# A change to a kernel

A Trainium2 kernel in raw Bass. Each change is traced through the code before it is run; then its result is given, and at the end why.

## The inputs

From the reference program:

~~~python
D_MODEL = 1024
BATCH = 1
SEQ = 512
DEPTH = 1
DEC_BATCH = 8
DEC_SEQ = 8
PAST_LEN = 256
PAGE_SIZE = 128
SSM_WIDTH = D_MODEL // 2
SSM_GROUP = 16
N_SSM_GROUPS = SSM_WIDTH // SSM_GROUP
SSM_STATE = 64
DT_MIN = 1e-3
DT_MAX = 1e-1
HEAD_DIM = 64
N_Q_HEADS = (D_MODEL // 2) // HEAD_DIM
N_KV_HEADS = 2
GQA = N_Q_HEADS // N_KV_HEADS
CMP_LEN = 32
CMP_STRIDE = 16
SLC_BLOCK = 64
TOP_N = 8
WINDOW = 512
Q_BLOCK = 128
NEG_INF = -1e30
FORCE_BONUS = 1e4
Q_W = N_Q_HEADS * HEAD_DIM
KV_W = 2 * N_KV_HEADS * HEAD_DIM
NSA_GATE_W = 3 * N_Q_HEADS
D_IN_PROJ = SSM_WIDTH + Q_W + 3 * KV_W + NSA_GATE_W + 2 * D_MODEL
N_EXPERT_GROUPS = 4
EXPERTS_PER_GROUP = 4
N_EXPERTS = N_EXPERT_GROUPS * EXPERTS_PER_GROUP
TOP_K_INNER = 2
D_FF_EXPERT = 256
MOE_CHUNK = 2048
PLE_DIM = 256
RMS_EPS = 1e-6
kernel_name = "hybrid_s5_nsa_hmoe_decode_step"
~~~

The reference program's inputs, by name, type and shape:

~~~text
x_prompt: float32 [1, 512, 1024]
x_sample: float32 [8, 8, 1024]
p_prompt: float32 [1, 1, 512, 256]
p_sample: float32 [1, 8, 8, 256]
cache_cmp_kv: float32 [1, 20, 128, 2, 2, 64]
cache_slc_kv: float32 [1, 20, 128, 2, 2, 64]
cache_win_kv: float32 [1, 8, 256, 2, 2, 64]
state_ssm: float32 [1, 8, 32, 64, 2]
page_table: int32 [8, 2]
norm1_g: float32 [1, 1024]
w_in: float32 [1, 1024, 3864]
ssm_lam_re: float32 [1, 32, 64]
ssm_lam_im: float32 [1, 32, 64]
ssm_log_dt: float32 [1, 32]
ssm_b_re: float32 [1, 32, 64, 16]
ssm_b_im: float32 [1, 32, 64, 16]
ssm_c_re: float32 [1, 32, 16, 64]
ssm_c_im: float32 [1, 32, 16, 64]
ssm_d: float32 [1, 512]
w_glu: float32 [1, 512, 512]
b_glu: float32 [1, 512]
cmp_pe: float32 [1, 2, 32, 64]
cmp_w1: float32 [1, 2, 32, 64, 64]
cmp_w2: float32 [1, 2, 64, 64]
w_ssm_out: float32 [1, 512, 1024]
w_nsa_out: float32 [1, 512, 1024]
w_o: float32 [1, 1024, 1024]
norm2_g: float32 [1, 1024]
w_route_group: float32 [1, 1024, 4]
b_route_group: float32 [1, 4]
w_route_expert: float32 [1, 1024, 16]
b_route_expert: float32 [1, 16]
w_exp_gate: float32 [1, 16, 1024, 256]
w_exp_up: float32 [1, 16, 1024, 256]
w_exp_down: float32 [1, 16, 256, 1024]
w_ple: float32 [1, 256, 1024]
w_ple_gate: float32 [1, 1024, 1024]
final_norm_g: float32 [1024]
~~~

## The kernel

This version passes the check below. Parts that the changes do not touch are left out, as marked.

~~~python
from contextlib import ExitStack
import math
import numpy as np
import concourse.bass as bass
from concourse import mybir
F32 = mybir.dt.float32
BF16 = mybir.dt.bfloat16
I32 = mybir.dt.int32
ALU = mybir.AluOpType
ACT = mybir.ActivationFunctionType
X = mybir.AxisListType.X
P = 128
D = 1024
KD = D // P
NP_, NSEQ, NDEC = 512, 8, 8
ROWS = NP_ + NSEQ * NDEC
# ... lines 17 to 20 left out
SSM_W, GRP, NG, NST = 512, 16, 32, 64
# ... lines 22 to 24 left out
NS = NG // 2
HD, NH, NKV, GQA = 64, 8, 2, 4
KVW = 256
COL_Q, COL_KV, COL_GA, COL_GB = 512, 1024, 1816, 2840
NKVG = 3 * KVW + 3 * NH
SCALE = HD ** -0.5
NEG = -1e30
CL, CS = 32, 16
# ... lines 33 to 35 left out
CJ_P = CT0 // CS
# ... lines 37 to 43 left out
RING = 6
GELU = ACT.Gelu_apprx_tanh
class Plan:
    def __init__(self):
        self.at, self.by, self.count, self.order = {}, {}, {}, []
    def add(self, key, engine):
        self.at[key] = len(self.order)
        self.order.append(key)
        self.count[engine] = self.count.get(engine, 0) + 1
        self.by[key] = (engine, self.count[engine])
    def done(self, key):
# ... lines 55 to 63 stand in the diff
ITEMS = attention_items()
GROUPS = []
for _i, _it in enumerate(ITEMS):
    if GROUPS and (ITEMS[GROUPS[-1][-1]][:3] == _it[:3]):
        GROUPS[-1].append(_i)
    else:
        GROUPS.append([_i])
# ... lines 71 to 89 stand in the diff
            steps.append(("turn", i - T_LAG))
        if 0 <= i - V_LAG < n:
            j = i - V_LAG
            steps.append(("value", j))
            if j == GROUPS[GROUP_OF[j]][-1]:
                steps.append(("gather", GROUP_OF[j]))
                if ITEMS[j][2] == 2:
                    late.append((i + O_LAG, GROUP_OF[j]))
# ... lines 98 to 103 stand in the diff
        for w in ("ga", "gb"):
            p.add((w, m, h), "act")
def gates_out(buf, n):
    return len(range(buf, n, 4))
def second_norm_steps():
    steps = []
# ... lines 110 to 119 left out
def embedding_steps():
    steps = [("product", NT - 1, 0), ("product", NT - 1, 1), ("turn", 0, 0)]
# ... lines 122 to 175 left out
    for what, i in attention_steps():
# ... lines 177 to 190 left out
    for what, t in second_norm_steps():
# ... lines 192 to 205 left out
    for what, t, c in embedding_steps():
# ... lines 207 to 214 left out
PLAN = make_plan()
# ... lines 216 to 222 left out
def build(nc, I, O):
# ... lines 224 to 234 left out
    with ExitStack() as ctx:
        def sem(name):
            return ctx.enter_context(nc.semaphore(name))
        def sb(name, shape, dt=F32, stack=ctx):
            return stack.enter_context(nc.sbuf_tensor(name, shape, dt))
        def flat(t):
            return (t if isinstance(t, bass.AP) else t[:]).rearrange("p a b -> p (a b)")
        ps = ctx.enter_context(nc.psum_tensor("ps", [P, 8, 512], F32))
        ident = sb("ident", [P, P])
        ident_b = sb("ident_b", [P, P], BF16)
        causal = sb("causal", [P, P], BF16)
# ... lines 246 to 258 left out
        hT = sb("hT", [P, KD, ROWS])
        gates = flat(hT).rearrange("p (m w n) -> p m w n", m=4, w=2)
        kv = sb("kv", [P, NT, NKVG])
        tgate = sb("tgate", [P, NT, 3 * NH])
        tgate_s = sb("tgate_s", [P, 4, 3])
        qg_t = sb("qg", [P, 2 * 4 * ROWS])
        qT = qg_t[:, 0:4 * ROWS].rearrange("p (g n) -> p g n", g=GQA)
# ... lines 266 to 304 left out
        with ExitStack() as late:
            onsaT = sb("onsaT", [P, 4, ROWS], stack=late)
            with ExitStack() as at:
                caches = sb("caches", [P, 2, NSEQ, 2, KVW], stack=at)
                kvct_t = sb("kvct", [P, 2 * CTOK], stack=at)
                kvct = kvct_t[:].rearrange("p (k n) -> p k n", k=2)
# ... lines 311 to 329 stand in the diff
                rs = sb("rs", [P, len(ITEMS)], stack=at)
                mx8 = sb("mx8", [P, NH], stack=at)
                rs8 = sb("rs8", [P, NH], stack=at)
                w8 = sb("w8", [P, 2, NH], stack=at)
                cm01 = sb("cm01", [P, 4, 32], stack=at)
                cmneg = sb("cmneg", [P, 4, 32], stack=at)
                csneg = sb("csneg", [P, 3, 32], stack=at)
# ... lines 337 to 343 stand in the diff
                mt = sb("mt", [P, 2, HALF], stack=fin_s)
                hn = sb("hn", [P, 2, D], stack=fin_s)
# ... lines 346 to 384 left out
        pe_done = sem("pe_done")
# ... lines 386 to 391 left out
        sq_done, rstd_done = sem("sum_squares"), sem("rstd_made")
# ... lines 393 to 399 stand in the diff
        gates_made, gd_out, gs_ld = sem("gates_made"), sem("gates_written"), sem("sample_gates_loaded")
        pt_ld = sem("page_table_loaded")
        w_cmp_zero, w2_ld, pe_ld, raw_ld = sem("w1_w2_zeroed"), sem("w2_loaded"), sem("embeddings_loaded"), [sem(f"raw_pages{i}") for i in range(NSEQ)]
        cache_ld = sem("caches_loaded")
# ... lines 404 to 410 stand in the diff
        lg_made, lg_exp = sem("logit_diffs"), sem("logit_exps")
# ... lines 412 to 427 left out
        def freed(key):
            last = PLAN.order[PLAN.at[key] - RING]
# ... lines 430 to 436 stand in the diff
            w_need[name] = (w_ld[i % NW], total[i % NW])
        def slot(name):
            return ring[W_AT[name] % NW]
        def wk(name, n, at=0, k=KD):
            return slot(name)[:, at:at + k * n].rearrange("p (k n) -> p k n", k=k)
# ... lines 442 to 445 left out
        def _(sp):
            xp = I["x_prompt"][0].rearrange("(t p) d -> p t d", p=P)
            xs = I["x_sample"].rearrange("s q d -> (s q) d")
            def rows(src, t, dst):
                a = src[0][:, t, :] if t < 4 else src[1]
                return sp.dma_start(dst[0:TILES[t], t, :], a)
            def load_weights(name):
# ... lines 453 to 456 left out
                def one(src, at, n, k=KD):
                    sp.dma_start(slot(name)[:, at:at + k * n].rearrange("p (k n) -> p k n", k=k),
                                 src.rearrange("(k p) n -> p k n", p=P)).then_inc(s, 16)
# ... lines 460 to 481 left out
                elif name[:3] == "w1k":
                    for h in range(NKV):
                        sp.dma_start(w1(int(name[3:]))[HD * h:HD * h + HD, :, HD * h:HD * h + HD],
                                     I["cmp_w1"][0][int(name[3:])].rearrange("i d e -> d i e")).then_inc(s, 16)
# ... lines 486 to 492 stand in the diff
                    one(w_in[:, COL_GB + at:COL_GB + at + 2 * P], 2048, 2 * P)
            for t in range(NT):
                rows((xp, xs), t, x_in).then_inc(x_ld[t], 16)
# ... lines 496 to 503 left out
            sp.wait_ge(*emptied(("kv", NT - 1, 1)))
            for n, (op, os) in enumerate(((o_cmp_p, o_cmp_s), (o_slc_p, o_slc_s), (o_win_p, None))):
                sp.dma_start(op[0, 0].rearrange("(t p) a h d -> p t (a h d)", p=P),
                             kv[:, 0:4, KVW * n:KVW * n + KVW]).then_inc(outs, 16)
                if os is not None:
                    sp.dma_start(os[0].rearrange("s q a h d -> (s q) (a h d)"),
                                 kv[0:64, 4, KVW * n:KVW * n + KVW]).then_inc(outs, 16)
# ... lines 511 to 572 left out
            load_weights("so")
            load_weights("no")
# ... lines 575 to 581 stand in the diff
                load_gates(m)
            sp.wait_ge(pe_done, PLAN.done(("o", len(GROUPS) - 1)))
            sp.wait_ge(*emptied(("o", len(GROUPS) - 1)))
            for t in range(NT):
                rows((xp, xs), t, x).then_inc(x_res, 16)
            sp.dma_start(w_rt[:, :, 0:4], I["w_route_group"][0].rearrange("(k p) n -> p k n", p=P)).then_inc(rt_ld, 16)
            sp.dma_start(w_rt[:, :, 4:20], I["w_route_expert"][0].rearrange("(k p) n -> p k n", p=P)).then_inc(rt_ld, 16)
            sp.dma_start(b_rt[:, 0:4], I["b_route_group"].broadcast_to([P, 4])).then_inc(rt_ld, 16)
            sp.dma_start(b_rt[:, 4:20], I["b_route_expert"].broadcast_to([P, 16])).then_inc(rt_ld, 16)
# ... lines 591 to 594 left out
            def load_gate_up(e, u):
                one = bass.ds(e, 1) if not isinstance(e, int) else slice(e, e + 1)
                sp.dma_start(wgu[:, u, :, :, :][:, 0], I["w_exp_gate"][0, one].rearrange("o (k p) n -> p (o k) n", p=P)).then_inc(gu_ld[u], 16)
                sp.dma_start(wgu[:, u, :, :, :][:, 1], I["w_exp_up"][0, one].rearrange("o (k p) n -> p (o k) n", p=P)).then_inc(gu_ld[u], 16)
            def load_down(e, u):
                one = bass.ds(e, 1) if not isinstance(e, int) else slice(e, e + 1)
# ... lines 601 to 635 left out
            for t in range(NT):
                sp.wait_ge(y_made, t + 1)
                dst = y_prompt[0][P * t:P * t + P, :] if t < 4 else ysm
# ... lines 639 to 641 left out
        def _(pool):
            count = [0]
            def link(ins):
                count[0] += 1
                ins.then_inc(pool_step, 1)
                pool.wait_ge(pool_step, count[0])
# ... lines 648 to 691 left out
            for n in range(NKV):
                lo, hi = HD * n, HD * (1 - n)
                for v in (w1(0), w1(1), w2):
                    pool.memset(v[lo:lo + HD, :, hi:hi + HD], 0.0).then_inc(w_cmp_zero, 1)
# ... lines 696 to 707 left out
            link(pool.iota(rowi[:, 0:1], [[0, 1]], base=0, channel_multiplier=1))
# ... lines 709 to 715 stand in the diff
                for par in range(2):
                    dstq = qpad[HD * k:HD * k + HD].rearrange("p (s two) n -> p s two n", two=2)[:, :, par,
# ... lines 718 to 723 stand in the diff
            pool.iota(row_f[:, 0], [[P, NT]], base=0, channel_multiplier=0, allow_small_or_imprecise_dtypes=True)
# ... lines 725 to 733 left out
            pool.wait_ge(pe_done, PLAN.done(("rt", NT - 1)))
            pool.wait_ge(*emptied(("first",)))
# ... lines 736 to 782 left out
        def _(pe):
# ... lines 784 to 787 left out
            def finish(ins):
                ins.then_inc(pe_done, 1)
            def product(out, pairs):
                for n, (a, b) in enumerate(pairs):
                    ins = pe.matmul(out, a, b, start=(n == 0), stop=(n == len(pairs) - 1))
                return ins
# ... lines 794 to 850 left out
            for i in range(8):
                o = begin(("k", i))
                for j in range(4):
                    s, lo = 4 * (i // 2) + j, 64 * (i % 2)
# ... lines 855 to 878 left out
            for i in range(8):
                o = begin(("y", i))
                for j in range(4):
                    s, lo = 4 * (i // 2) + j, 64 * (i % 2)
# ... lines 883 to 909 left out
            for i in range(10):
# ... lines 911 to 913 left out
                for u in range(2):
                    for k in range(2):
                        src = kv[:, 2 * i + u, P * k:P * k + P] if i < 2 else rawc[:, i - 2, u, P * k:P * k + P]
# ... lines 917 to 928 left out
            pe.wait_ge(w2_ld, 16 * NKV)
            pe.wait_ge(w_cmp_zero, 3 * NKV)
            for k in range(2):
                o = begin(("pre", k))
                pe.wait_ge(*w_need[f"w1k{k}"])
                finish(product(o[:, 0:NBLK], [(w1(k)[:, i], kvct[:, k, i:i + CS * (NBLK - 1) + 1:CS]) for i in range(CL)]))
            o = begin(("kc",))
# ... lines 936 to 944 stand in the diff
                if t < 3:
                    ins = pe.matmul(o[0:32, P * t:P * t + P], cx[:, 1, 1, j:j + 32], w2[:, 1], start=True, stop=True)
# ... lines 947 to 950 left out
            pe.wait_ge(consts, 2)
# ... lines 952 to 957 stand in the diff
                    o = begin(("kts", r, i))
                    pe.wait_ge(cache_ld, 16 * 17)
                    for j in range(4):
                        ins = pe.transpose(o[:, P * j:P * j + P], caches[:, r, 2 * i + j // 2, j % 2, 0:P], ident[:])
# ... lines 962 to 985 stand in the diff
                            pe.matmul(o[:, PAST:PAST + 64], qpad[:, 2 * b + u], kt[:, r - 1, NP_:ROWS], start=(u == 0), stop=False)
                        finish(pe.matmul(o[:, PAST:PAST + 64], ident_b[:], new_mask[:, b], start=False, stop=True))
                    else:
                        j = CJ_S + 2 * SJ * b
                        n = min(32, NBLK - j)
                        finish(product(o[:, 0:n], [(qpad[:, 2 * b + u], kc[:, j:j + n]) for u in range(2)]))
# ... lines 992 to 999 stand in the diff
                        at += n
                    finish(ins)
                elif what == "value":
                    g = GROUP_OF[i]
                    pe.wait_ge(*emptied(("t", i)))
                    if g >= 2 and i == GROUPS[g][0]:
                        pe.wait_ge(s_gath, g - 1)
# ... lines 1007 to 1019 stand in the diff
                    else:
                        ins = pe.matmul(o[:, 0:256].rearrange("p (a n) -> p a n", a=2), q[0:32, 0:P],
                                        vcs[0:32, b].unsqueeze(1).broadcast_to([32, 2, P]), start=True, stop=True)
# ... lines 1023 to 1036 stand in the diff
            for m in range(KD):
                for h in range(2):
# ... lines 1039 to 1043 left out
            pe.wait_ge(merged_made, 2 * KD)
# ... lines 1045 to 1168 left out
        def turn(eng, i, copy, take, empty):
            kind, b = ITEMS[i][0], ITEMS[i][1]
            o = take(("t", i))
            if i > V_LAG - T_LAG:
                eng.wait_ge(s_val, i - (V_LAG - T_LAG))
            q = pt[:, i % (V_LAG - T_LAG + 1)]
# ... lines 1175 to 1185 stand in the diff
                o = take(key + (k,))
# ... lines 1187 to 1193 left out
        def _(act):
            def col(ap, n):
                return ap.rearrange("(k p) -> p k", p=P)
            act.dma_start(g_cols[:, 0], col(I["norm1_g"][0], KD), allow_slow_non_contiguous=True).then_inc(gains_ld, 16)
            act.dma_start(g_cols[:, 1], col(I["norm2_g"][0], KD), allow_slow_non_contiguous=True).then_inc(gains_ld, 16)
            def take(key):
                act.wait_ge(pe_done, PLAN.done(key))
                return bank(key)
            def empty(ins):
                ins.then_inc(drained["act"], 1)
            def copy(key, dst, src):
                empty(act.activation(dst, src, ACT.Copy))
# ... lines 1206 to 1293 left out
            for m in range(4):
                for h in range(2):
                    o = take(("glu", m, h))
                    empty(act.activation(gluT[:, m, HALF * h:HALF * h + HALF], o[:, 0:HALF], ACT.Tanh,
                                         bias=stat[:, 3, m:m + 1], scale=0.5))
# ... lines 1299 to 1310 left out
            copy(None, kt[:, :, NP_:ROWS], o[:, 0:P].rearrange("p (r n) -> p r n", r=2))
# ... lines 1312 to 1318 stand in the diff
                    o = take(("s", i))
                    n = sum(item_keys(ITEMS[i]))
# ... lines 1321 to 1329 stand in the diff
                elif what == "cached":
# ... lines 1331 to 1334 left out
            for t in range(NT):
                p = TILES[t]
                act.wait_ge(*emptied(("wo", t, 1)))
                if t == 0:
                    act.wait_ge(pe_done, PLAN.done(("bb", KD - 1, 1)))
                act.activation(junk[0:p, 0:D], x[0:p, t], ACT.Square, accum_out=stat[0:p, 0, t:t + 1]).then_inc(sq_done, 1)
                act.wait_ge(sq_done, NT + t + 1)
            def take_product(t, c):
                if t >= 3:
                    act.wait_ge(pe_done, PLAN.done(("h2T", t, 1)))
# ... lines 1345 to 1413 left out
        def _(dve):
            count = [0]
            def link(ins):
                count[0] += 1
                ins.then_inc(dve_step, 1)
                dve.wait_ge(dve_step, count[0])
            def tt(out, a, b, op):
                return dve.tensor_tensor(out, a, b, op)
# ... lines 1422 to 1424 left out
            def empty(ins):
                ins.then_inc(drained["dve"], 1)
# ... lines 1427 to 1439 left out
            lr, li, dt, er, an, kk, ra, rb, mg, sn, cs, den, t0, t1, cr, ci, a1 = (sm[:, j] for j in range(17))
# ... lines 1441 to 1497 left out
            sc = [P, NS, GRP]
# ... lines 1499 to 1579 left out
            dve.wait_ge(masks, 1)
# ... lines 1581 to 1589 left out
            tt(new_mask[:], nmk[:, 1], nmk[:, 2], ALU.add).then_inc(row_masks, 1)
# ... lines 1591 to 1594 left out
            for k in range(2):
                o = take(("pre", k))
# ... lines 1597 to 1631 stand in the diff
                            dve.wait_ge(*emptied(("s", i - 3)))
# ... lines 1633 to 1635 left out
                        dve.tensor_reduce(nm[:, i:i + 1], sct[:, 0:32], axis=X, op=ALU.max, negate=True).then_inc(s_max, 1)
                elif what == "turn" and i % 2:
                    turn(dve, i, lambda d, s: dve.tensor_copy(d, s), take, empty)
                elif what == "gather":
                    g = i
                    last = GROUPS[g][-1]
                    kind, b, r, h = ITEMS[last]
# ... lines 1643 to 1695 stand in the diff
                    cut = slice(HALF * h, HALF * h + HALF)
# ... lines 1697 to 1868 left out
def kernel(**inputs):
# ... lines 1870 to 1872 left out
    arrays, ins, outs = {}, {}, []
# ... lines 1874 to 1876 left out
        ins[name] = nc.dram_tensor(f"in_{name}", a.shape, mybir.dt.from_np(a.dtype), kind="ExternalInput").ap()
    for i, shape in enumerate(_OUTS):
        outs.append(nc.dram_tensor(f"out_{i}", shape, F32, kind="ExternalOutput").ap())
# ... lines 1880 to 1882 left out
~~~

## The check

Each version is built for the chip and then run in the instruction-level simulator with its race detector on. The run must end, and the outputs must be finite and agree with the reference within bounds. A version can fail by a data race, a semaphore race, a deadlock, NaN or inf, wrong values, a read of memory that it has not written, or a refusal by the build. The simulator fills memory that was never written with NaN and refuses most reads of bytes that still belong to an earlier tile.

## Change 1, to the kernel above

~~~diff
--- before.py
+++ after.py
@@ -55,9 +55,6 @@
         return self.at[key] + 1
 def attention_items():
     items = []
-    for b in range(4):
-        items += [("c", b, 0, 0)]
-        items += [("p", b, r, h) for r in (1, 2) for h in range(NH)]
     for t in range(NSEQ // 2):
         items += [("sc", t, 0, 0), ("s", t, 1, 0), ("s", t, 2, 0)]
     return items
@@ -71,19 +68,11 @@
 GROUP_OF = {i: g for g, m in enumerate(GROUPS) for i in m}
 T_LAG, V_LAG, O_LAG = 3, 5, 2
 def item_keys(it):
-    kind, b = it[0], it[1]
-    if kind == "p":
-        return [128] * (b + 1)
-    if kind == "c":
-        return [128, 128]
-    return [32] if kind == "sc" else [128, 128, 64]
+    return [32] if it[0] == "sc" else [128, 128, 64]
 def attention_steps():
-    steps, late = [], []
+    steps, late = [("cached", i) for i in range(8)], []
     n = len(ITEMS)
-    first = [it[0] for it in ITEMS].index("sc")
     for i in range(n + V_LAG + O_LAG):
-        if 0 <= i - (first - 8) < 8:
-            steps.append(("cached", i - (first - 8)))
         if i < n:
             steps.append(("score", i))
         if 0 <= i - T_LAG < n:
@@ -98,6 +87,48 @@
         if late and late[0][0] == i:
             steps.append(("out", late.pop(0)[1]))
     return steps
+UNITS = [(b, r, half) for b in range(4) for r in (1, 2) for half in range(2)]
+U_LAG, PBUFS, PTS = 2, 3, 6
+def unit_chunks(u):
+    b, r, half = UNITS[u]
+    return (["c"] if r == 1 else []) + list(range(b + 1))
+def prompt_steps():
+    steps = []
+    for i in range(len(UNITS) + U_LAG):
+        if i < len(UNITS):
+            b, r, half = UNITS[i]
+            if (r, half) == (1, 0):
+                steps.append(("cs", b, 0))
+            steps.append(("s", i, 0))
+            if (r, half) == (1, 0):
+                steps.append(("cw", b, 0))
+        v = i - U_LAG
+        if v >= 0:
+            chunks = unit_chunks(v)
+            for k, c in enumerate(chunks):
+                steps.append(("t", v, c))
+                if k:
+                    steps.append(("v", v, chunks[k - 1]))
+            steps.append(("v", v, chunks[-1]))
+            if UNITS[v][1:] == (2, 1):
+                steps.append(("o", UNITS[v][0], 0))
+        if i < len(UNITS):
+            steps.append(("w", i, 0))
+    return steps
+PROMPT = prompt_steps()
+SLOT_OF, TURN_OF, TAKEN_BY = {}, {}, {}
+for _w, _i, _c in PROMPT:
+    if _w == "cs":
+        SLOT_OF["c", _i] = len(SLOT_OF)
+    elif _w == "s":
+        for _k in range(2):
+            SLOT_OF["s", _i, _k] = len(SLOT_OF)
+    elif _w == "t":
+        TURN_OF[_i, _c] = len(TURN_OF)
+        _e = "act" if _c == 3 else "dve"
+        TAKEN_BY[_i, _c] = (_e, 1 + sum(_x == _e for _x, _ in TAKEN_BY.values()))
+N_SLOTS, N_TURNS = len(SLOT_OF), len(TURN_OF)
+N_TAKEN = {e: sum(x == e for x, _ in TAKEN_BY.values()) for e in ("act", "dve")}
 KD_A = 3
 def gate_jobs(p, m):
     for h in range(2):
@@ -311,19 +342,24 @@
                 kts = kvct_t[:, 0:2 * NSEQ * PAST].rearrange("p (r s n) -> p r s n", r=2, s=NSEQ)
                 pe_r = flat(hT)[0:2 * CL, 4096:4096 + 2 * HD].rearrange("p (u d) -> p u d", u=2)
                 w2 = flat(hT)[:, 4224:4224 + 2 * P].rearrange("p (k e) -> p k e", k=2)
-                cxr = sb("cxr", [P, 4, 32], stack=at)
                 rawc = flat(hT)[:, 0:NSEQ * 2 * KVW].rearrange("p (s u n) -> p s u n", s=NSEQ, u=2)
                 cx = sb("cx", [P, 2, 2, NBLK], stack=at)
                 cc = sb("cc", [P, 2], stack=at)
                 kc = sb("kc", [P, NBLK], stack=at)
-                vcbd = sb("vcbd", [P, NKV, GQA, HD], stack=at)
+                kcbd = sb("kcbd", [P, NKV, 32], stack=at)
+                vcp = sb("vcp", [32, P], stack=at)
                 vcs = sb("vcs", [32, 4, P], stack=at)
                 kt = sb("kt", [P, 2, ROWS], stack=at)
                 qpad = sb("qpad", [P, NSEQ, P], stack=at)
-                pb = sb("pb", [P, T_LAG + 1, 512], stack=at)
-                pt = sb("pt", [P, V_LAG - T_LAG + 1, 512], stack=at)
-                ob = sb("ob", [P, 2, 512], stack=at)
-                tmp_o = sb("tmp_o", [P, 512], stack=at)
+                work = sb("work", [P, 10, 512], stack=at)
+                probs = [flat(hT)[:, 0:2048], flat(hT)[:, 2048:4096], flat(work[:, 0:4])]
+                ptp = work[:, 4:10]
+                pb, pt, ob, tmp_o = work[:, 0:4], work[:, 4:7], work[:, 7:9], work[:, 9]
+                pc = sb("pc", [P, 256], stack=at)
+                nm_p = sb("nm_p", [P, N_SLOTS, 2], stack=at)
+                rs_p = sb("rs_p", [P, N_SLOTS, 2], stack=at)
+                w_p = sb("w_p", [P, len(UNITS), 2, 2], stack=at)
+                w_c = sb("w_c", [P, NH], stack=at)
                 sct = sb("sct", [P, 256], stack=at)
                 osd = sb("osd", [P, 2, 2, HD], stack=at)
                 nm = sb("nm", [P, len(ITEMS)], stack=at)
@@ -337,7 +373,7 @@
                 sel4 = sb("sel4", [P, 4], stack=at)
                 rowi = sb("rowi", [P, 3], I32, stack=at)
                 rowf = sb("rowf", [P, 4], stack=at)
-                nmk = pb[:].rearrange("p i n -> p (i n)")[:, 0:3 * 4 * 64].rearrange("p (i j n) -> p i j n", i=3, j=4)
+                nmk = flat(work[:, 0:4])[:, 0:3 * 4 * 64].rearrange("p (i j n) -> p i j n", i=3, j=4)
             with ExitStack() as fin_s:
                 merged = sb("merged", [P, KD, ROWS], stack=fin_s)
                 x = sb("x", [P, NT, D], stack=fin_s)
@@ -393,7 +429,6 @@
         u_out, uc_ld, k_out, w_toep = sem("u_written"), sem("u_by_chunks"), [sem(f"taps_written{u}") for u in range(2)], sem("toeplitz_loaded")
         dt_done, angles, trig = sem("dt_made"), sem("angles_made"), sem("sin_cos_made")
         powers, v_made, g_made = sem("powers_made"), sem("v_made"), sem("g_made")
-        half_done = sem("first_kv_head_done")
         ucg_made = sem("u_by_groups")
         w_zero, ud_made, walked, y_gelu = sem("toeplitz_zeroed"), sem("skip_made"), sem("states_walked"), sem("y_activated")
         glu_made, fin_out, outs = sem("glu_made"), sem("states_written"), sem("outputs_written")
@@ -404,7 +439,11 @@
         cmp_g = sem("cmp_gelu")
         masks, row_masks, qpad_made = sem("masks_made"), sem("row_masks_made"), sem("qpad_made")
         bglu_half, si_made = sem("glu_bias_halved"), sem("silu_made")
-        s_max, s_prob, s_val, s_gath = sem("score_max"), sem("probabilities"), sem("values_done"), sem("values_taken")
+        s_max, s_val, s_gath = sem("score_max"), sem("values_done"), sem("values_taken")
+        pr_scores, pr_max, pr_exp, pr_wts = sem("prompt_scores"), sem("prompt_max"), sem("prompt_exp"), sem("prompt_weights")
+        pr_scaled, pc_ready, pr_turned, pr_values = sem("prompt_scaled"), sem("compressed_scaled"), sem("prompt_turned"), sem("prompt_values")
+        pr_took = {"dve": sem("prompt_taken_dve"), "act": sem("prompt_taken_act")}
+        pr_taken = sem("prompt_out_taken")
         osd_made = sem("sample_outputs")
         merged_made = sem("merged_made")
         x_res, hn_made = sem("x_reloaded"), sem("hn_made")
@@ -430,7 +469,7 @@
             return drained[PLAN.by[last][0]], PLAN.by[last][1]
         def emptied(key):
             return drained[PLAN.by[key][0]], PLAN.by[key][1]
-        w_parts = {"g%d" % i: 2 for i in range(KD // 2)} | {"q": KD * NKV, "w1k0": NKV, "w1k1": NKV}
+        w_parts = {"g%d" % i: 2 for i in range(KD // 2)} | {"q": KD * NKV, "w1k0": NKV, "w1k1": NKV, "no": NKV}
         w_need, total = {}, [0] * NW
         for i, (name, _) in enumerate(WEIGHTS):
             total[i % NW] += 16 * w_parts.get(name, 1)
@@ -486,7 +525,9 @@
                 elif name == "so":
                     one(I["w_ssm_out"][0], 0, D, 4)
                 elif name == "no":
-                    one(I["w_nsa_out"][0], 0, D, 4)
+                    for h in range(NKV):
+                        sp.dma_start(wk("no", D, 0, 4)[HD * h:HD * h + HD],
+                                     I["w_nsa_out"][0].rearrange("(h m d) n -> h d m n", h=NKV, m=GQA)[h]).then_inc(s, 16)
                 else:
                     at = 2 * P * int(name[1:])
                     one(w_in[:, COL_GA + at:COL_GA + at + 2 * P], 0, 2 * P)
@@ -575,7 +616,7 @@
             load_weights("wo0")
             def load_gates(m):
                 sp.dma_start(gates[:, m % 4], tg_dram[m]).then_inc(tg_ld[m % 4], 16)
-            sp.wait_ge(pe_done, PLAN.done(("vcs",)))
+            sp.wait_ge(pr_turned, N_TURNS)
             for b in range(4):
                 sp.wait_ge(tg_out[b], 16 * gates_out(b, 2 * KD))
             for m in range(4):
@@ -709,7 +750,7 @@
             link(pool.iota(csneg[:, 0, :], [[1, 32]], base=0, channel_multiplier=0, allow_small_or_imprecise_dtypes=True))
             pool.iota(nmk[:, 0], [[-16, 4], [1, 64]], base=0, channel_multiplier=0,
                       allow_small_or_imprecise_dtypes=True).then_inc(masks, 1)
-            pool.memset(vcbd[:], 0.0).then_inc(masks, 1)
+            pool.memset(kcbd[:], 0.0).then_inc(masks, 1)
             link(pool.memset(qpad[:], 0.0))
             pool.wait_ge(*emptied(("q", 3, 1)))
             for k in range(NKV):
@@ -718,6 +759,13 @@
                                 64 * par + 32 * k:64 * par + 32 * k + 32].rearrange("p s (g q) -> p s g q", g=GQA)
                     srcq = qT[HD * k:HD * k + HD, :, NP_:ROWS].rearrange("p g (s two q) -> p s two g q", two=2, q=NDEC)[:, :, par]
                     pool.tensor_copy(dstq, srcq).then_inc(qpad_made, 1)
+            for what, i, _ in PROMPT:
+                if what == "w":
+                    n = P * (UNITS[i][0] + 1)
+                    p4 = probs[i % PBUFS][:, 0:4 * n].rearrange("p (h n) -> p h n", h=4)
+                    pool.wait_ge(pr_wts, i + 1)
+                    pool.tensor_tensor(p4, p4, w_p[:, i].rearrange("p a b -> p (a b)").unsqueeze(2).broadcast_to([P, 4, n]), ALU.mult
+                                       ).then_inc(pr_scaled, 1)
             pool.wait_ge(pe_done, PLAN.done(("o", len(GROUPS) - 1)))
             pool.wait_ge(*emptied(("o", len(GROUPS) - 1)))
             pool.iota(slot_no[:], [[1, P]], base=1, channel_multiplier=0, allow_small_or_imprecise_dtypes=True)
@@ -936,9 +984,8 @@
             pe.wait_ge(cmp_g, 1)
             finish(pe.matmul(o[:, 0:NBLK], w2[:, 0], cx[:, 0, 1], start=True, stop=True))
             o = begin(("vcp",))
-            pe.wait_ge(cmp_g, 3)
-            finish(pe.matmul(o[:, 0:P], cxr[:].rearrange("p g j -> p (g j)"), w2[:, 1],
-                             start=True, stop=True))
+            pe.wait_ge(cmp_g, 2)
+            finish(pe.matmul(o[0:32, 0:P], cx[:, 1, 1, CJ_P:CJ_P + 32], w2[:, 1], start=True, stop=True))
             o = begin(("vcs",))
             for t in range(4):
                 j = CJ_S + 2 * SJ * t
@@ -952,6 +999,73 @@
             pe.wait_ge(row_masks, 1)
             pe.wait_ge(qpad_made, 4)
             pe.wait_ge(*emptied(("vcs",)))
+            for what, i, c in PROMPT:
+                if what == "cs":
+                    at = SLOT_OF["c", i]
+                    if at >= 2:
+                        pe.wait_ge(pr_exp, at - 1)
+                    for m in range(GQA):
+                        ins = pe.matmul(ps[:, 2 * (at % 2), 64 * m:64 * m + 64], qT[:, m, P * i:P * i + P],
+                                        kcbd[:].rearrange("p k j -> p (k j)"), start=True, stop=True)
+                    ins.then_inc(pr_scores, 1)
+                elif what == "s":
+                    b, r, half = UNITS[i]
+                    n = P * (b + 1)
+                    for k in range(2):
+                        at = SLOT_OF["s", i, k]
+                        if at >= 2:
+                            pe.wait_ge(pr_exp, at - 1)
+                        for kh in range(NKV):
+                            pe.matmul(ps[:, 2 * (at % 2) + kh, n - P:n], ident_b[:], causal[:], start=True, stop=False,
+                                      skip_group_check=True)
+                    for k in range(2):
+                        at = SLOT_OF["s", i, k]
+                        for kh in range(NKV):
+                            lo = HD * kh
+                            ins = pe.matmul(ps[:, 2 * (at % 2) + kh, 0:n], qT[lo:lo + HD, 2 * half + k, P * b:P * b + P],
+                                            kt[lo:lo + HD, r - 1, 0:n], start=False, stop=True, skip_group_check=True)
+                        ins.then_inc(pr_scores, 1)
+                elif what == "t":
+                    at = TURN_OF[i, c]
+                    if at >= 2:
+                        last = [k for k in TURN_OF if TURN_OF[k] == at - 2][0]
+                        pe.wait_ge(pr_took[TAKEN_BY[last][0]], TAKEN_BY[last][1])
+                    b, r, half = UNITS[i]
+                    n = P * (b + 1)
+                    if c == "c":
+                        pe.wait_ge(pc_ready, b + 1)
+                    else:
+                        pe.wait_ge(pr_scaled, i + 1)
+                    for kh in range(NKV):
+                        for k in range(2):
+                            to = P * (2 * kh + k)
+                            if c == "c":
+                                src = 32 * (2 * (2 * half + k) + kh)
+                                ins = pe.transpose(ps[0:32, 4 + at % 2, to:to + P], pc[:, src:src + 32], ident[:])
+                            else:
+                                src = (2 * k + kh) * n + P * c
+                                ins = pe.transpose(ps[:, 4 + at % 2, to:to + P], probs[i % PBUFS][:, src:src + P], ident[:])
+                    ins.then_inc(pr_turned, 1)
+                elif what == "v":
+                    at = TURN_OF[i, c]
+                    pe.wait_ge(pr_took[TAKEN_BY[i, c][0]], TAKEN_BY[i, c][1])
+                    b, r, half = UNITS[i]
+                    first = (r, half) == (1, 0) and c == "c"
+                    if first and b >= 2:
+                        pe.wait_ge(pr_taken, b - 1)
+                    vcol = KVW * r + P
+                    rows = 32 if c == "c" else P
+                    for kh in range(NKV):
+                        lo = HD * kh
+                        v = vcp[0:32, lo:lo + HD] if c == "c" else kv[:, c, vcol + lo:vcol + lo + HD]
+                        ins = pe.matmul(ps[lo:lo + HD, 6 + b % 2, 256 * half:256 * half + 256], v,
+                                        ptp[0:rows, at % PTS, 256 * kh:256 * kh + 256], start=first, stop=(r == 2 and c == b),
+                                        skip_group_check=True)
+                    ins.then_inc(pr_values, 1)
+            pe.wait_ge(pr_exp, N_SLOTS)
+            for eng in ("act", "dve"):
+                pe.wait_ge(pr_took[eng], N_TAKEN[eng])
+            pe.wait_ge(pr_taken, 4)
             for what, i in attention_steps():
                 if what == "cached":
                     r, i = i // 4, i % 4
@@ -962,24 +1076,9 @@
                     finish(ins)
                     continue
                 kind, b, r, h = ITEMS[i] if what in ("score", "turn", "value") else ITEMS[GROUPS[i][0]]
-                kh, m = h // GQA, h % GQA
-                lo = HD * kh
                 if what == "score":
                     o = begin(("s", i))
-                    if kind == "p":
-                        n = P * (b + 1)
-                        pe.matmul(o[:, 0:n], qT[lo:lo + HD, m, P * b:P * b + P], kt[lo:lo + HD, r - 1, 0:n], start=True, stop=False)
-                        finish(pe.matmul(o[:, n - P:n], ident_b[:], causal[:], start=False, stop=True))
-                    elif kind == "c":
-                        for hh in range(NH):
-                            if hh == GQA:
-                                ins.then_inc(half_done, 1)
-                                pe.wait_ge(half_done, b + 1)
-                            l = HD * (hh // GQA)
-                            ins = pe.matmul(o[:, 32 * hh:32 * hh + 32], qT[l:l + HD, hh % GQA, P * b:P * b + P],
-                                            kc[l:l + HD, CJ_P:CJ_P + 32], start=True, stop=True)
-                        finish(ins)
-                    elif kind == "s":
+                    if kind == "s":
                         pe.wait_ge(*emptied(("kts", 1, 3)))
                         product(o[:, 0:PAST], [(qpad[:, 2 * b + u], kts[:, r - 1, 2 * b + u]) for u in range(2)])
                         for u in range(2):
@@ -992,8 +1091,6 @@
                 elif what == "turn":
                     o = begin(("t", i))
                     pe.wait_ge(*emptied(("s", i)))
-                    if kind == "c":
-                        pe.wait_ge(s_prob, b + 1)
                     at = 0
                     for c, n in enumerate(item_keys(ITEMS[i])):
                         ins = pe.transpose(o[0:n, P * c:P * c + P], pb[:, i % (T_LAG + 1), at:at + n], ident[:])
@@ -1007,13 +1104,7 @@
                     o = ps[:, RING + g % 2, :]
                     vcol = KVW * r + P
                     q = pt[:, i % (V_LAG - T_LAG + 1)]
-                    if kind == "p":
-                        ins = product(o[:, HD * h:HD * h + HD],
-                                      [(q[:, P * c:P * c + P], kv[:, c, vcol + lo:vcol + lo + HD]) for c in range(b + 1)])
-                    elif kind == "c":
-                        for k in range(NKV):
-                            ins = pe.matmul(o[:, 256 * k:256 * k + 256], q[:, P * k:P * k + P], vcbd[:, k], start=True, stop=True)
-                    elif kind == "s":
+                    if kind == "s":
                         ins = product(o[:, 0:256].rearrange("p (a n) -> p a n", a=2),
                                       [(q[:, P * c:P * c + P], caches[:, r - 1, 2 * b:2 * b + 2, c, P:KVW]) for c in range(2)]
                                       + [(q[0:64, 256:384], kv[0:64, 4, vcol:vcol + P].unsqueeze(1).broadcast_to([64, 2, P]))])
@@ -1023,14 +1114,8 @@
                     ins.then_inc(s_val, 1)
                 elif what == "out":
                     o = begin(("o", i))
-                    if b < 4 and kind == "p":
-                        pe.wait_ge(s_gath, i + 1)
-                        pe.wait_ge(osd_made, b + 1)
-                        for k in range(4):
-                            ins = pe.transpose(o[:, P * k:P * k + P], ob[:, b % 2, P * k:P * k + P], ident[:])
-                    else:
-                        pe.wait_ge(osd_made, 4 + b + 1)
-                        ins = pe.transpose(o[:, 0:P], osd[:, b % 2], ident[:])
+                    pe.wait_ge(osd_made, b + 1)
+                    ins = pe.transpose(o[:, 0:P], osd[:, b % 2], ident[:])
                     finish(ins)
             pe.wait_ge(*emptied(("o", len(GROUPS) - 1)))
             pe.wait_ge(glu_made, 8)
@@ -1175,11 +1260,15 @@
             if kind == "s":
                 copy(q[:, 0:256], o[:, 0:256])
                 empty(copy(q[0:64, 256:384], o[0:64, 256:384]))
-            elif kind == "sc":
+            else:
                 empty(copy(q[0:32, 0:P], o[0:32, 0:P]))
-            else:
-                n = P * len(item_keys(ITEMS[i]))
-                empty(copy(q[:, 0:n], o[:, 0:n]))
+        def turned_probs(eng, i, c, copy):
+            at = TURN_OF[i, c]
+            rows = 32 if c == "c" else P
+            eng.wait_ge(pr_turned, at + 1)
+            if at >= PTS:
+                eng.wait_ge(pr_values, at - PTS + 1)
+            copy(ptp[0:rows, at % PTS], ps[0:rows, 4 + at % 2, :]).then_inc(pr_took[TAKEN_BY[i, c][0]], 1)
         def turned_norm(dve, t, key, which, take, empty):
             p = TILES[t]
             for k in range(2):
@@ -1312,7 +1401,25 @@
             for k in range(2):
                 act.wait_ge(*emptied(("pre", k)))
                 act.activation(cx[:, k, 1], cx[:, k, 0], GELU).then_inc(cmp_g, 1)
-            act.activation(cxr[:], cx[:, 1, 0, CJ_P:CJ_P + 32].unsqueeze(1).broadcast_to([P, 4, 32]), GELU).then_inc(cmp_g, 1)
+            for what, i, c in PROMPT:
+                if what == "cs":
+                    act.wait_ge(pr_max, SLOT_OF["c", i] + 1)
+                    if i:
+                        act.wait_ge(pr_turned, TURN_OF[4 * i - 3, "c"] + 1)
+                    act.activation(pc[:], sct[:], ACT.Exp).then_inc(pr_exp, 1)
+                elif what == "s":
+                    n = P * (UNITS[i][0] + 1)
+                    if i >= PBUFS:
+                        act.wait_ge(pr_turned, TURN_OF[i - PBUFS, unit_chunks(i - PBUFS)[-1]] + 1)
+                    for k in range(2):
+                        at = SLOT_OF["s", i, k]
+                        act.wait_ge(pr_max, at + 1)
+                        for kh in range(NKV):
+                            ins = act.activation(probs[i % PBUFS][:, (2 * k + kh) * n:(2 * k + kh) * n + n], ps[:, 2 * (at % 2) + kh, 0:n],
+                                                 ACT.Exp, bias=nm_p[:, at, kh:kh + 1], accum_out=rs_p[:, at, kh:kh + 1])
+                        ins.then_inc(pr_exp, 1)
+                elif what == "t" and TAKEN_BY[i, c][0] == "act":
+                    turned_probs(act, i, c, lambda d, v: act.activation(d, v, ACT.Copy))
             for what, i in attention_steps():
                 if what == "score":
                     kind = ITEMS[i][0]
@@ -1321,9 +1428,7 @@
                     if i > T_LAG:
                         act.wait_ge(pe_done, PLAN.done(("t", i - T_LAG - 1)))
                     act.wait_ge(s_max, i + 1)
-                    if kind == "c":
-                        empty(act.activation(pb[:, i % (T_LAG + 1), 0:n], sct[:, 0:n], ACT.Exp))
-                    elif kind == "sc":
+                    if kind == "sc":
                         empty(act.activation(pb[:, i % (T_LAG + 1), 0:n], sct[:, 0:n], ACT.Exp, bias=nm[:, i:i + 1], accum_out=rs[:, i:i + 1]))
                     else:
                         empty(act.activation(pb[:, i % (T_LAG + 1), 0:n], o[:, 0:n], ACT.Exp, bias=nm[:, i:i + 1], accum_out=rs[:, i:i + 1]))
@@ -1597,35 +1702,63 @@
                 link(dve.tensor_copy(cc[:, k:k + 1], o[:, 0:1]))
                 empty(dve.tensor_scalar(cx[:, k, 0], o[:, 0:NBLK], cc[:, k:k + 1], None, ALU.add))
             o = take(("kc",))
+            dve.wait_ge(masks, 2)
+            for k in range(NKV):
+                dve.tensor_copy(kcbd[HD * k:HD * k + HD, k], o[HD * k:HD * k + HD, CJ_P:CJ_P + 32])
             empty(dve.tensor_copy(kc[:], o[:, 0:NBLK]))
             o = take(("vcp",))
-            dve.wait_ge(masks, 2)
-            for g in range(4):
-                ins = dve.tensor_copy(vcbd[32 * g:32 * g + 32, :, g], o[32 * g:32 * g + 32, 0:P].rearrange("p (k n) -> p k n", k=NKV))
-            empty(ins)
+            empty(dve.tensor_copy(vcp[:], o[0:32, 0:P]))
             o = take(("vcs",))
             link(dve.memset(vcs[:], 0.0))
             dve.tensor_copy(vcs[:, 0:3], o[0:32, 0:3 * P].rearrange("p (t n) -> p t n", t=3))
             empty(dve.tensor_copy(vcs[0:31, 3], o[0:31, 3 * P:4 * P]))
             dve.wait_ge(gs_ld, 16 * 16)
             dve.wait_ge(gates_made, NT + 2)
+            h8 = [P, NH, 32]
+            sv = sct[:].rearrange("p (h j) -> p h j", h=NH)
+            pv = pc[:].rearrange("p (h j) -> p h j", h=NH)
+            def gates_of(b, r):
+                return tgate[:, b].rearrange("p (k m r) -> p r m k", k=NKV, m=GQA)[:, r]
+            for what, i, c in PROMPT:
+                if what == "cs":
+                    at = SLOT_OF["c", i]
+                    dve.wait_ge(pr_scores, at + 1)
+                    v = ps[:, 2 * (at % 2), 0:256].rearrange("p (h j) -> p h j", h=NH)
+                    link(tt(sv, v, cmneg[:, i:i + 1].broadcast_to(h8), ALU.add))
+                    link(dve.tensor_reduce(mx8[:], sv, axis=X, op=ALU.max))
+                    tt(sv, sv, mx8[:].unsqueeze(2).broadcast_to(h8), ALU.subtract).then_inc(pr_max, 1)
+                elif what == "s":
+                    n = P * (UNITS[i][0] + 1)
+                    for k in range(2):
+                        at = SLOT_OF["s", i, k]
+                        dve.wait_ge(pr_scores, at + 1)
+                        dve.tensor_reduce(nm_p[:, at], ps[:, 2 * (at % 2):2 * (at % 2) + 2, 0:n], axis=X, op=ALU.max, negate=True
+                                          ).then_inc(pr_max, 1)
+                elif what == "cw":
+                    dve.wait_ge(pr_exp, SLOT_OF["c", i] + 1)
+                    link(dve.tensor_reduce(rs8[:], pv, axis=X, op=ALU.add))
+                    link(tt(pv, pv, cm01[:, i:i + 1].broadcast_to(h8), ALU.mult))
+                    link(dve.reciprocal(w_c[:], rs8[:]))
+                    link(tt(w_c[:].rearrange("p (m k) -> p m k", k=NKV), w_c[:].rearrange("p (m k) -> p m k", k=NKV), gates_of(i, 0), ALU.mult))
+                    tt(pv, pv, w_c[:].unsqueeze(2).broadcast_to(h8), ALU.mult).then_inc(pc_ready, 1)
+                elif what == "w":
+                    b, r, half = UNITS[i]
+                    at = SLOT_OF["s", i, 0]
+                    dve.wait_ge(pr_exp, at + 2)
+                    link(dve.reciprocal(w_p[:, i], rs_p[:, at:at + 2]))
+                    tt(w_p[:, i], w_p[:, i], gates_of(b, r)[:, 2 * half:2 * half + 2], ALU.mult).then_inc(pr_wts, 1)
+                elif what == "t" and TAKEN_BY[i, c][0] == "dve":
+                    turned_probs(dve, i, c, lambda d, v: dve.tensor_copy(d, v))
+                elif what == "o":
+                    dve.wait_ge(pr_values, TURN_OF[UNITS.index((i, 2, 1)), i] + 1)
+                    dve.tensor_copy(onsaT[:, :, P * i:P * i + P], ps[:, 6 + i % 2].rearrange("p (m n) -> p m n", m=4)).then_inc(pr_taken, 1)
             for what, i in attention_steps():
                 if what == "score":
                     kind, b, r, h = ITEMS[i]
                     o = take(("s", i))
                     n = sum(item_keys(ITEMS[i]))
-                    if kind in "ps":
+                    if kind == "s":
                         dve.tensor_reduce(nm[:, i:i + 1], o[:, 0:n], axis=X, op=ALU.max, negate=True).then_inc(s_max, 1)
-                    elif kind == "c":
-                        v = o[:, 0:256].rearrange("p (h j) -> p h j", h=NH)
-                        sv = sct[:].rearrange("p (h j) -> p h j", h=NH)
-                        pv = pb[:, i % (T_LAG + 1), 0:256].rearrange("p (h j) -> p h j", h=NH)
-                        link(tt(sv, v, cmneg[:, b:b + 1].broadcast_to([P, NH, 32]), ALU.add))
-                        link(dve.tensor_reduce(mx8[:], sv, axis=X, op=ALU.max))
-                        tt(sv, sv, mx8[:].unsqueeze(2).broadcast_to([P, NH, 32]), ALU.subtract).then_inc(s_max, 1)
-                        dve.wait_ge(*emptied(("s", i)))
-                        link(dve.tensor_reduce(rs8[:], pv, axis=X, op=ALU.add))
-                        tt(pv, pv, cm01[:, b:b + 1].broadcast_to([P, NH, 32]), ALU.mult).then_inc(s_prob, 1)
                     else:
                         m = min(32, NBLK - (CJ_S + 2 * SJ * b))
                         if b:
@@ -1643,53 +1776,31 @@
                     o = ps[:, RING + g % 2, :]
                     dve.wait_ge(s_val, last + 1)
                     w = w8[:, g % 2]
-                    if kind in "cp":
-                        src = rs8[:] if kind == "c" else rs[:, GROUPS[g][0]:last + 1]
-                        link(dve.reciprocal(w, src))
-                        link(tt(w, w, tgate[:, b, r:3 * NH:3], ALU.mult))
-                        wb = w.unsqueeze(2).broadcast_to([P, NH, HD])
-                        ov = o.rearrange("p (h n) -> p h n", h=NH)
-                        dst = ob[:, b % 2] if r == 0 else tmp_o[:]
-                        if r == 0 and b >= 2:
-                            dve.wait_ge(*emptied(("o", GROUP_OF[ITEMS.index(("p", b - 2, 2, NH - 1))])))
-                        ins = tt(dst.rearrange("p (h n) -> p h n", h=NH), ov, wb, ALU.mult)
-                        ins.then_inc(s_gath, 1)
-                        dve.wait_ge(s_gath, g + 1)
-                        if r:
-                            ins = tt(ob[:, b % 2], ob[:, b % 2], tmp_o[:], ALU.add)
-                            if r == 2:
-                                ins.then_inc(osd_made, 1)
-                            else:
-                                link(ins)
-                    else:
-                        link(dve.reciprocal(w[:, 0:1], rs[:, last:last + 1]))
-                        link(dve.tensor_scalar(w[:, 4:8], sel4[:], w[:, 0:1], tgate_s[:, b, r:r + 1], ALU.mult, ALU.mult))
-                        wb = w[:, 4:8].unsqueeze(2).broadcast_to([P, 4, HD])
-                        ov = o[:, 0:256].rearrange("p (h n) -> p h n", h=4)
-                        dst = ob[:, b % 2, 0:256] if r == 0 else tmp_o[:, 0:256]
-                        ins = tt(dst.rearrange("p (h n) -> p h n", h=4), ov, wb, ALU.mult)
-                        ins.then_inc(s_gath, 1)
-                        dve.wait_ge(s_gath, g + 1)
-                        if r:
-                            link(tt(ob[:, b % 2, 0:256], ob[:, b % 2, 0:256], tmp_o[:, 0:256], ALU.add))
-                        if r == 2:
-                            ow = ob[:, b % 2, 0:256].rearrange("p (h n) -> p n h", h=4)
-                            if b >= 2:
-                                dve.wait_ge(*emptied(("o", GROUP_OF[ITEMS.index(("s", b - 2, 2, 0))])))
-                            dve.tensor_reduce(osd[:, b % 2, 0], ow, axis=X, op=ALU.add)
-                            dve.tensor_reduce(osd[:, b % 2, 1], ow, axis=X, op=ALU.add).then_inc(osd_made, 1)
+                    link(dve.reciprocal(w[:, 0:1], rs[:, last:last + 1]))
+                    link(dve.tensor_scalar(w[:, 4:8], sel4[:], w[:, 0:1], tgate_s[:, b, r:r + 1], ALU.mult, ALU.mult))
+                    wb = w[:, 4:8].unsqueeze(2).broadcast_to([P, 4, HD])
+                    ov = o[:, 0:256].rearrange("p (h n) -> p h n", h=4)
+                    dst = ob[:, b % 2, 0:256] if r == 0 else tmp_o[:, 0:256]
+                    ins = tt(dst.rearrange("p (h n) -> p h n", h=4), ov, wb, ALU.mult)
+                    ins.then_inc(s_gath, 1)
+                    dve.wait_ge(s_gath, g + 1)
+                    if r:
+                        link(tt(ob[:, b % 2, 0:256], ob[:, b % 2, 0:256], tmp_o[:, 0:256], ALU.add))
+                    if r == 2:
+                        ow = ob[:, b % 2, 0:256].rearrange("p (h n) -> p n h", h=4)
+                        if b >= 2:
+                            dve.wait_ge(*emptied(("o", GROUP_OF[ITEMS.index(("s", b - 2, 2, 0))])))
+                        dve.tensor_reduce(osd[:, b % 2, 0], ow, axis=X, op=ALU.add)
+                        dve.tensor_reduce(osd[:, b % 2, 1], ow, axis=X, op=ALU.add).then_inc(osd_made, 1)
                 elif what == "out":
-                    kind, b, r, h = ITEMS[GROUPS[i][0]]
+                    b = ITEMS[GROUPS[i][0]][1]
                     o = take(("o", i))
-                    if kind == "p":
-                        empty(dve.tensor_copy(onsaT[:, :, P * b:P * b + P], o.rearrange("p (k n) -> p k n", k=4)))
-                    else:
-                        at = NP_ + 2 * NDEC * b
-                        for e in range(2):
-                            dv = onsaT[HD * e:HD * e + HD, :, at:at + 2 * NDEC].rearrange("p k (a q) -> p a k q", a=2)
-                            sv = o[HD * e:HD * e + HD, 0:P].rearrange("p (a k e q) -> p a k e q", a=2, k=4, e=2)[:, :, :, e]
-                            ins = dve.tensor_copy(dv, sv)
-                        empty(ins)
+                    at = NP_ + 2 * NDEC * b
+                    for e in range(NKV):
+                        dv = onsaT[HD * e:HD * e + HD, :, at:at + 2 * NDEC].rearrange("p m (a q) -> p a m q", a=2)
+                        so = o[HD * e:HD * e + HD, 0:P].rearrange("p (a k m q) -> p a k m q", a=2, k=NKV, m=GQA)[:, :, e]
+                        ins = dve.tensor_copy(dv, so)
+                    empty(ins)
             for m in range(KD):
                 for h in range(2):
                     dve.wait_ge(tg_ld[m % 4], 16 * (m // 4 + 1))
~~~

### Trace

1. Hunks in order.
   - `attention_items` keeps 12 sample items. `item_keys` shrinks and `attention_steps` puts the eight "cached" steps first.
   - New `UNITS`, `PROMPT`, `SLOT_OF`, `TURN_OF`, `TAKEN_BY`.
   - SBUF: `cxr`, `vcbd` go. `kcbd`, `vcp`, `work`, `pc`, `nm_p`, `rs_p`, `w_p`, `w_c` come. `probs` aliases `hT` and `work`.
   - Semaphores: `half_done`, `s_prob` go and eleven `pr_*`/`pc_*` ones come.
   - "no" is loaded in two parts. The gates load waits on `pr_turned`.
   - Pool memsets `kcbd` and scales probabilities. PE gets a prompt loop on banks 0-7. ACT and DVE get matching loops. The sample output regroups heads.

2. Counts. There are 16 units. Slots are 4 + 32 = 36. Turns are 4(1+2+3+4) = 40 plus 8 compressed = 48. ACT takes chunk 3 of the four b=3 units, so 4; DVE takes 44. Sample groups are 12; the last "out" falls at i = 11+5+2 = 18 and the range has 19 trips, so it is emitted.

3. Space. Removed per partition: 512+2048+8192+6144+4096+2048 = 23040 B. Added: 256+512+20480+1024+288+288+256+32 = 23136 B. `nm` and `rs` lose 68 columns each, 544 B. The total falls.

4. Can PE overwrite a score bank still being read? Slot `at` uses banks `2*(at%2)+kh`. Slot 2 waits `pr_exp` >= 1, slot 3 >= 2, slot 35 >= 34, so slot at-2 is always exponentiated. DVE's reduction precedes through `pr_max`. For a "cs" slot, ACT reads `sct`, but only after DVE's `pr_max`, which follows the bank read. Closed.

5. Does the mask-first accumulation give the right sum? `ident_b`/`causal` with `start=True` clears the bank's bits and sets columns n-128..n. The q matmul with `start=False` over 0..n overwrites clear columns and adds to set ones, as the Trainium skill's PSUM page says. Row tiles 0 and 64 go to different banks, so the old `half_done` hazard has no counterpart. "cs" uses all 128 rows with block-diagonal `kcbd`, one row tile.

6. Values: bank `6+b%2`. `first` is true only for half 0, r=1, "c". Each kh start clears its own two quadrants over the whole bank, so half 1 finds clear bits and overwrites, then everything accumulates until r=2, c=b. No other start touches that bank for this b. For b=2, `pr_taken` >= 1 protects bank 6. DVE's "o" waits for the last unit's last turn plus one, and `pr_values` rises once per turn in turn order. Closed.

7. Turns: bank `4+at%2` waits for the taker of at-2 by its own engine's count. `ptp[at%6]` is refilled after `pr_values` >= at-5. At the first trips at=0,1 the ring banks must be empty: `emptied(("vcs",))` and DVE order cover `pre`, `kc`, `vcp`. The slot before those, `ktn`, fed `kt`; the exact wait is left out. The argument rests on that wait.

8. Probability buffers. Unit 3 reuses buffer 0 after unit 0's last chunk turned; unit 15 after unit 12's. PE's turn waited `pr_scaled`, Pool waited `pr_wts`, DVE waited `pr_exp` >= at+2, so every writer is ordered. Buffers 0 and 1 cover `hT` columns 0..4095, formerly `rawc`; the first exp follows `pr_scores`, after PE's `rawc` transposes. `w2` starts at 4224, clear of them. Buffer 2 covers `nmk`; PE waited `row_masks`. The gates load waits for all 48 turns, which also places it after `vcs` read `w2`. Could `pb`, `pt` or `ob` later race with `ptp` or buffer 2? PE waits for all slots, all takes and `pr_taken` 4 before sample scores, and the sample writers wait on PE. Closed.

9. Compressed part. DVE writes `sct`, ACT exponentiates to `pc`, and "cw" waits `pr_exp`. For b=1, ACT waits unit 1's "c" turn (4*1-3 = 1), and for b=3 unit 9; these are the half-1 units. `sct` is rewritten only after "cw" saw the exp. The first "sc" item writes `sct` after PE's `pr_exp` >= 36. `kcbd` is zeroed before `masks` 2, filled by DVE ahead of the `kc` increment, and PE waits on `vcs`. `vcp` needs `cmp_g` 2, which the two remaining GELUs give.

10. Could the engines deadlock? Iteration i=4: PE "cs" then "s" needs the c slot's exp. ACT's needs unit 1's "c" turn, issued in iteration 3. Unit i's exp needs unit i-3 turned, in iteration i-1. The unit v turns in iteration v+2 need Pool's scaling after DVE's "w" in iteration v. All engines follow `PROMPT` order, so each wait points backwards. Last trips i=16,17 only turn, multiply and empty. SP's new wait comes after its issue of "wo0"; whether a later load feeds the prompt is answered by the printed lines after it: gates, then a wait on the last "o".

11. Layouts. Probabilities sit at (2k+kh)n; `w_p` is [k, kh]; `gates_of` yields [m, k] from (k m r), sliced at 2*half. The compressed head is m*2+kh, matching `src`. Turned columns are 128(2kh+k), and the value output column is 128*m with partition 64*kh+d. "no" is loaded as h d m n, the same order. Sample rows are (a k m q), as `qpad` packs them, and go to partitions 64*e. These agree.

12. Operands. Pool's multiply has SBUF operands only. DVE reads one PSUM operand. The reduction spans two banks, both written over 0:n, giving [P,2]. The `no` part count is 2, matching two DMAs. `kt` and `qT` prompt writes precede through ACT's GELU increments and `qpad_made`; their copies are partly left out. `kt` and `qpad` also move about 1.8 KiB in the allocation; whether earlier-phase buffers underneath are finished rests on unseen lines.

13. Nothing found fails. The riskiest new access is ACT's write of `probs[0]` over `hT`, where raw pages lay. PE's in-order completion and the chain `pr_scores`, `pr_max` close it, with `pr_turned` 48 closing the gates load at the other end. The remaining risk is a race from the shifted allocation or an unseen wait. The forecast is a pass.

Verdict before the run: it passes the check (chance of passing: 80 in 100).

### Result

The version passed the check. It also gave the right result on a Trainium2 chip.

## Why change 1 passed

A near version failed with a data race:

~~~text
PsumBankConflict: PSUM bank conflict (core 0): DVE READ(ps) and the earlier PE WRITE(ps) both use PSUM bank 6, partitions 0-31, and nothing orders them: the earlier instruction is PE instruction #1060 and engine DVE is only synchronized with PE instructions through #1059.
Prior Instruction I-2520 :  PE Matmult wait:S[prompt_taken_dve]>=6 out=[dt.float32@ps_set+3328:[[4096, 64], [1, 256]]] in=[dt.float32@work_set+4608:[[5120, 128], [1, 256]], dt.float32@kv_set+640:[[3960, 128], [1, 64]]] start_tensor_calc=False stop_tensor_calc=True tile_size=(128, 64) tile_position=(0, 0) 
[cut]
~~~

From that version to this one:

~~~diff
--- before.py
+++ after.py
@@ -444,5 +444,5 @@
         pr_scaled, pc_ready, pr_turned, pr_values = sem("prompt_scaled"), sem("compressed_scaled"), sem("prompt_turned"), sem("prompt_values")
         pr_took = {"dve": sem("prompt_taken_dve"), "act": sem("prompt_taken_act")}
-        pr_out, pr_taken = sem("prompt_out"), sem("prompt_out_taken")
+        pr_taken = sem("prompt_out_taken")
         osd_made = sem("sample_outputs")
         merged_made = sem("merged_made")
@@ -1063,6 +1063,4 @@
                                         skip_group_check=True)
                     ins.then_inc(pr_values, 1)
-                elif what == "o":
-                    pe.sem_inc(pr_out, 1)
             pe.wait_ge(pr_exp, N_SLOTS)
             for eng in ("act", "dve"):
@@ -1753,5 +1751,5 @@
                     turned_probs(dve, i, c, lambda d, v: dve.tensor_copy(d, v))
                 elif what == "o":
-                    dve.wait_ge(pr_out, i + 1)
+                    dve.wait_ge(pr_values, TURN_OF[UNITS.index((i, 2, 1)), i] + 1)
                     dve.tensor_copy(onsaT[:, :, P * i:P * i + P], ps[:, 6 + i % 2].rearrange("p (m n) -> p m n", m=4)).then_inc(pr_taken, 1)
             for what, i in attention_steps():
~~~

The easiest place to break was the handoff of output banks `6 + b % 2` from PE to DVE. The passing version waits `dve.wait_ge(pr_values, TURN_OF[UNITS.index((i, 2, 1)), i] + 1)`, and `pr_values` is raised by `ins.then_inc(pr_values, 1)` on the second head's matmul. For i=0 the target is turn 5 plus 1, so 6. MATMULs complete in program order, as the Trainium skill's TensorE page says, so that count covers both heads' writes.

The near version used `pe.sem_inc(pr_out, 1)` and `dve.wait_ge(pr_out, i + 1)`. The skill's PSUM page says that an increment on a sequencer instruction can fire while a matmul is in flight. The message shows it: DVE reads bank 6 while synchronized only through #1059, and #1060 is a matmul to column 256, partitions 0-63. Its operands are `work` slot 9 (`ptp` slot 5) and `kv` column 640 (r=2, c=0), and it waits for `prompt_taken_dve` >= 6: the last value product of block 0, first head.

Reuse is closed by `pe.wait_ge(pr_taken, b - 1)` for b >= 2. Score banks are closed by `pr_exp` >= `at - 1`, and turn banks by the taker's count.

The trace in hindsight. The forecast was right. Step 6 decided it: it named the wait of "o", the count per turn and the reuse guard, though it did not say that the increment sits on the matmul itself.

Recounted: 36 slots, 48 turns (44 taken by DVE, 4 by ACT), 23040 B removed against 23136 B added, 544 B saved in `nm` and `rs`, and units 1 and 9 for the compressed turns.

Step 7's account of the ring banks before the first turns, and step 12's view of the shifted allocation and the `kt` and `qT` copies, rested on left-out lines. The simulator pass settles these for the checker, and the chip run gave the right result.

To carry over. When one wait replaces several in a PE to DVE handoff through PSUM, check that the semaphore counted is not raised by a separate sequencer increment that can fire while the last matmul into the bank is in flight. Then recount the target for the first block.
